# A change to a kernel

A Trainium2 kernel in Tile. Each change is traced through the code before it is run; then its result is given, and at the end why.

## The inputs

From the reference program:

~~~python
D_MODEL = 2048
BATCH = 1
SEQ = 256
DEPTH = 1
GLA_HEADS = 4
GLA_DK = 128
GLA_DV = 256
GLA_GATE_RANK = 16
GLA_GATE_NORM = 16.0
GLA_CHUNK = 64
SWA_Q_HEADS = 16
SWA_KV_HEADS = 4
SWA_GROUP = SWA_Q_HEADS // SWA_KV_HEADS
SWA_HEAD_DIM = 64
SWA_WINDOW = 128
SWA_BLOCK = 128
N_GROUPS = 4
EXPERTS_PER_GROUP = 16
N_EXPERTS = N_GROUPS * EXPERTS_PER_GROUP
EXPERT_TOP_K = 2
D_EXPERT = 256
RMS_EPS = 1e-6
GLA_QK_W = GLA_HEADS * GLA_DK
GLA_V_W = GLA_HEADS * GLA_DV
SWA_Q_W = SWA_Q_HEADS * SWA_HEAD_DIM
SWA_KV_W = SWA_KV_HEADS * SWA_HEAD_DIM
MIX_WIDTH = GLA_V_W + SWA_Q_W
IN_SPLITS = (GLA_QK_W, GLA_QK_W, GLA_V_W, GLA_V_W, GLA_GATE_RANK, SWA_Q_W, SWA_KV_W, SWA_KV_W)
IN_WIDTH = GLA_QK_W * 2 + GLA_V_W * 2 + GLA_GATE_RANK + SWA_Q_W + SWA_KV_W * 2
kernel_name = "hymba_gla_swa_sink_alibi_hmoe"
_drawn_inputs = setup_inputs
def setup_inputs(seed: int = 0) -> dict:
    key = jax.random.key(seed)
    ks = jax.random.split(key, 20)
    L, D = DEPTH, D_MODEL
    nrm = lambda k, shape, scale: jax.random.normal(k, shape, jnp.float32) * scale
    return {
        "x": nrm(ks[0], (BATCH, SEQ, D), 1.0),
        "norm_mix_g": 1.0 + nrm(ks[1], (L, D), 0.02),
        "w_in": nrm(ks[2], (L, D, IN_WIDTH), D ** -0.5),
        "w_gk_up": nrm(ks[3], (L, GLA_GATE_RANK, GLA_QK_W), GLA_GATE_RANK ** -0.5),
        "b_gk": nrm(ks[4], (L, GLA_QK_W), 0.1) + 2.0,
        "gla_norm_g": 1.0 + nrm(ks[5], (L, GLA_HEADS, GLA_DV), 0.02),
        "swa_sinks": nrm(ks[6], (L, SWA_Q_HEADS), 0.5),
        "w_out": nrm(ks[7], (L, MIX_WIDTH, D), MIX_WIDTH ** -0.5),
        "norm_ffn_g": 1.0 + nrm(ks[8], (L, D), 0.02),
        "w_group": nrm(ks[9], (L, D, N_GROUPS), D ** -0.5),
        "b_group": nrm(ks[10], (L, N_GROUPS), 0.01),
        "w_router": nrm(ks[11], (L, D, N_EXPERTS), D ** -0.5),
        "b_router": nrm(ks[12], (L, N_EXPERTS), 0.01),
        "w_gate": nrm(ks[13], (L, N_EXPERTS, D, D_EXPERT), D ** -0.5),
        "w_up": nrm(ks[14], (L, N_EXPERTS, D, D_EXPERT), D ** -0.5),
        "w_down": nrm(ks[15], (L, N_EXPERTS, D_EXPERT, D), D_EXPERT ** -0.5),
        "norm_final_g": 1.0 + nrm(ks[16], (D,), 0.02),
    }
def setup_inputs(seed=0):
    import zlib
    import numpy as np
    out = dict(_drawn_inputs(seed))
    spreads = {}
    factors = {'b_group': 8.0,
     'b_router': 10.019,
     'norm_final_g': 24.478,
     'gla_norm_g': 3.119,
     'swa_sinks': 3.733}
    for name, (base, spread) in spreads.items():
        noise = np.random.default_rng([zlib.crc32(name.encode()), seed]).standard_normal(out[name].shape)
        drawn = base * np.exp(spread * noise) if base else spread * noise
        out[name] = __import__('jax').numpy.asarray(drawn.astype(out[name].dtype))
    for name, factor in factors.items():
        out[name] = (out[name] * factor).astype(out[name].dtype)
    return out
~~~

## The kernel

This version passes the check below.

~~~python
from contextlib import ExitStack
import concourse.bass as bass
import concourse.tile as tile
from concourse import mybir
from concourse.masks import make_identity
from concourse._compat import with_exitstack
F32 = mybir.dt.float32
F32R = mybir.dt.float32r
BF16 = mybir.dt.bfloat16
U32 = mybir.dt.uint32
I32 = mybir.dt.int32
AF = mybir.ActivationFunctionType
OP = mybir.AluOpType
AX = mybir.AxisListType
PSUM = bass.MemoryType.PSUM
P = 128
T = 256
NT = T // P
D = 2048
KT = D // P
EPS = 1e-6
GH, GDK, GDV, GR, GC = 4, 128, 256, 16, 64
GATE_NORM = 16.0
SH, SKV, SHD, SW = 16, 4, 64, 128
NG, EPG, NE, DE = 4, 16, 64, 256
SLOTS = 32
EB = P // SLOTS
IW = 4624
NEG = -1.0e30
C_GQ, C_GK, C_GV, C_GR, C_GLR, C_SQ, C_SK, C_SV = 0, 512, 1024, 2048, 3072, 3088, 4112, 4368
_DBG = None
_MK = None
def mk(l):
    if _MK:
        _MK(l)
def dbg(tc, name, ap):
    if _DBG is not None:
        _DBG(tc, name, ap)
@with_exitstack
def hymba_kernel(ctx: ExitStack, tc, x, norm_mix_g, w_in, w_gk, gla_norm_g, swa_sinks, w_out, norm_ffn_g, ffn_g_route, w_route,
                 b_route, w_gate, w_up, w_down, norm_final_g, out):
    nc = tc.nc
    V, A, G, TE, SP = nc.vector, nc.scalar, nc.gpsimd, nc.tensor, nc.sync
    out = out[0]
    cst = ctx.enter_context(tc.tile_pool(name="cst", bufs=1))
    sm = ctx.enter_context(tc.tile_pool(name="sm", bufs=2))
    ps = ctx.enter_context(tc.tile_pool(name="ps", bufs=4, space=PSUM))
    def pool(name, side="left"):
        p = tc.tile_pool(name=name, bufs=1, side=side, reuse_waits="tile")
        return p, p.__enter__()
    def close(p):
        p[0].__exit__(None, None, None)
    NW1, NW2, NW3, NS, NT2 = 4, 2, 2, 3, 10
    W = {0: pool("w1")}
    pl_t2 = pool("t2")
    pl_pj = pool("pj")
    pl_acc = pool("acc", "right")
    pl_sp = pool("sp", "right")
    pl_xt = pool("xt", "right")
    def t2(shape, name, dt=F32):
        return pl_t2[1].tile(shape, dt, name=name, tag="t", bufs=NT2)
    def tg(shape, name, dt=F32):
        return pl_pj[1].tile(shape, dt, name=name, tag="g", bufs=6)
    def pacc(name, shape=(P, 512)):
        return ps.tile(list(shape), F32, name=name, tag="acc", bufs=4)
    def ptmp(name, shape=(P, 512)):
        return ps.tile(list(shape), F32, name=name, tag="tmp", bufs=4)
    def row(ap, n):
        return bass.AP(tensor=ap.tensor, offset=ap.offset, ap=[[0, P], [1, n]])
    ms = W[0][1].tile([P, 2, 8, T], F32R, name="ms", tag="w", bufs=NW1)
    G.memset(ms[:, 0, 0, 0:2].bitcast(F32), 0.0)
    msh, msl = ms[:, 0], ms[:, 1]
    acc = pl_acc[1].tile([P, NT, D], F32, name="acc")
    gmT = cst.tile([P, KT], F32, name="gmT")
    A.dma_start(gmT, norm_mix_g)
    def load_x(h):
        for t in range(NT):
            s = slice(h * (D // 2), (h + 1) * (D // 2))
            SP.dma_start(acc[:, t, s], x[t * P:(t + 1) * P, s])
    ident = cst.tile([P, P], F32, name="ident")
    make_identity(nc, ident)
    def raw(shape, name, ring=0):
        return W[ring][1].tile(shape, F32, name=name, tag="w", bufs=(NW1, NW2, NW3)[ring])
    def load_w(src, c0, n, k0, name):
        w = raw([P, 8, n], name)
        SP.dma_start(w, src[k0 * P:(k0 + 8) * P, c0:c0 + n].rearrange("(k p) c -> p k c", p=P))
        return w
    def split(w, k0, n, name):
        hl = pl_sp[1].tile([P, 2, 2, n], F32R, name=name, tag="s", bufs=NS)
        A.activation(hl[:, 0], w[:, k0:k0 + 2, :], AF.Copy)
        V.tensor_sub(hl[:, 1], w[:, k0:k0 + 2, :], hl[:, 0].bitcast(F32))
        return hl
    def passes(pt, ah, al, wh, wl, first, last):
        for i, (a, w) in enumerate(((ah, wh), (ah, wl), (al, wh))):
            TE.matmul(pt, a, w, start=first and i == 0, stop=last and i == 2)
    def product(pt, ah, al, src, c0, n, k0, first, last, name, w=None):
        if w is None:
            w = load_w(src, c0, n, k0, name)
        for q in range(4):
            hl = split(w, 2 * q, n, f"{name}s{q}")
            for t in range(NT):
                for k in range(2):
                    kk = 2 * q + k
                    s = slice(t * P, (t + 1) * P)
                    passes(pt[t], ah[:, kk, s], al[:, kk, s], hl[:, 0, k, :], hl[:, 1, k, :],
                           first and kk == 0, last and kk == 7)
    mk("xT")
    load_x(0)
    w0 = [load_w(w_in, C_GLR, 272, 0, "wig_0")]
    load_x(1)
    w0.append(load_w(w_in, C_GLR, 272, 8, "wig_1"))
    xh = pl_xt[1].tile([P, KT, T], F32R, name="xh")
    xl = pl_xt[1].tile([P, KT, T], F32R, name="xl")
    for k in range(KT):
        p = ptmp(f"pxt{k}")
        for t in range(NT):
            TE.transpose(p[:, t * P:(t + 1) * P], acc[:, t, k * P:(k + 1) * P], ident)
        A.activation(xh[:, k, :], p[:, :T], AF.Copy, scale=gmT[:, k:k + 1])
        V.scalar_tensor_tensor(xl[:, k, :], p[:, :T], gmT[:, k:k + 1], xh[:, k, :].bitcast(F32),
                               op0=OP.mult, op1=OP.subtract)
    mk("consts")
    mhalf = cst.tile([P, 8], F32, name="mhalf")
    V.memset(mhalf, -0.5)
    def rsqrt_mean(dst, ss, n, width):
        tmp = sm.tile([P, 2], F32, name="rs_tmp")
        V.tensor_scalar(tmp[:, :width], ss, 1.0 / n, EPS, op0=OP.mult, op1=OP.add)
        G.tensor_tensor(dst, tmp[:, :width], mhalf[:, :width], op=OP.pow)
    def squares(dst, src, name):
        j = t2([P, 512], name)
        A.activation(j, src, AF.Square, accum_out=dst)
    pj = pl_pj[1]
    m12 = pj.tile([P, 2 * P], F32, name="m12")
    m3 = pj.tile([P, P], F32, name="m3")
    aT = pj.tile([P, P], F32, name="aT")
    g16 = 1.0 / GATE_NORM
    G.memset(m12, 0.0)
    G.memset(m3, 0.0)
    G.memset(aT, 0.0)
    for c in range(2):
        s = slice(c * GC, (c + 1) * GC)
        G.memset(m12[s, P + c * GC:P + (c + 1) * GC], g16)
        G.affine_select(m12[s, P + c * GC:P + (c + 1) * GC], m12[s, P + c * GC:P + (c + 1) * GC],
                        pattern=[[1, GC]], compare_op=OP.is_ge, fill=0.0, base=0, channel_multiplier=-1)
        G.memset(m3[s, s], g16)
        G.affine_select(m3[s, s], m3[s, s], pattern=[[-1, GC]], compare_op=OP.is_gt, fill=0.0, base=0,
                        channel_multiplier=1)
        G.memset(aT[s, s], 1.0)
        G.affine_select(aT[s, s], aT[s, s], pattern=[[1, GC]], compare_op=OP.is_ge, fill=0.0, base=0,
                        channel_multiplier=-1)
        lo = slice(c * GC, c * GC + GC // 2)
        hi = slice(c * GC + GC // 2, (c + 1) * GC)
        V.tensor_scalar(m12[lo, s], m12[lo, P + c * GC:P + (c + 1) * GC], -g16, None, op0=OP.add)
        V.tensor_copy(m12[hi, s], m12[hi, P + c * GC:P + (c + 1) * GC])
    own = pj.tile([P, P], F32, name="own")
    G.memset(own, 1.0)
    G.affine_select(own, own, pattern=[[-1, P]], compare_op=OP.is_ge, fill=0.0, base=0, channel_multiplier=1)
    rel = pj.tile([P, P], F32, name="rel")
    G.iota(rel, pattern=[[-1, P]], base=P, channel_multiplier=1, allow_small_or_imprecise_dtypes=True)
    V.scalar_tensor_tensor(rel, own, -float(P), rel, op0=OP.mult, op1=OP.add)
    sinks = pj.tile([P, SH], F32, name="sinks")
    G.dma_start(sinks, row(swa_sinks, SH))
    gng = pj.tile([P, GH * GDV], F32, name="gng")
    G.dma_start(gng, row(gla_norm_g, GH * GDV))
    wgk = pj.tile([GR + 1, GH * GDK], F32, name="wgk")
    G.dma_start(wgk, w_gk)
    chunks = {"g": (C_GLR, 272), "s1": (C_SQ + 256, 512), "s2": (C_SQ + 768, 512), "sv": (C_SV, 256),
              "gk": (C_GK, 512), "gq": (C_GQ, 512), "r0": (C_GR, 512), "r1": (C_GR + 512, 512),
              "v0": (C_GV, 512), "v1": (C_GV + 512, 512)}
    gqk = pj.tile([P, NT, 1024], F32, name="gqk")
    gr = pj.tile([P, NT, 1024], F32, name="gr")
    sq = pj.tile([P, NT, 1024], F32, name="sq", tag="sqv", bufs=1)
    glr = pj.tile([P, NT, GR], F32, name="glr")
    glrT = pj.tile([GR + 1, T], F32, name="glrT")
    V.memset(glrT, 1.0)
    skd, sv = {}, {}
    def project(c):
        c0, n = chunks[c]
        pt = [pacc(f"pj{c}_{t}", (P, n)) for t in range(NT)]
        for half in range(2):
            product(pt, xh[:, 8 * half:8 * half + 8], xl[:, 8 * half:8 * half + 8], w_in, c0, n, 8 * half,
                    half == 0, half == 1, f"wi{c}_{half}", w0[half] if c == "g" else None)
        return pt
    def scaled(dst, src, t, r=None):
        A.activation(dst, src, AF.Copy, scale=(rx if r is None else r)[:, t:t + 1])
    def evac(c, pt):
        for t in range(NT):
            p = pt[t]
            if c == "g":
                scaled(glr[:, t, :], p[:, :GR], t)
                scaled(sq[:, t, 0:256], p[:, GR:GR + 256], t, rxs)
            elif c == "gk":
                scaled(gqk[:, t, 512:1024], p, t)
            elif c == "gq":
                scaled(gqk[:, t, 0:512], p, t, rxg)
            elif c in ("v0", "v1"):
                j = int(c[1])
                scaled(gv[:, t, j * 512:(j + 1) * 512], p, t)
            elif c in ("r0", "r1"):
                j = int(c[1])
                s = slice(j * 512, (j + 1) * 512)
                A.activation(gr[:, t, s], p, AF.Silu, scale=rx[:, t:t + 1])
                V.tensor_mul(gr[:, t, s], gr[:, t, s], gng[:, s])
            elif c == "s1":
                scaled(sq[:, t, 256:768], p, t, rxs)
            elif c == "s2":
                scaled(sq[:, t, 768:1024], p[:, 0:256], t, rxs)
                skd[t] = t2([P, SKV, 2, SHD], "skd")
                for j in range(2):
                    scaled(skd[t][:, :, j, :], p[:, 256:512].rearrange("p (k d) -> p k d", d=SHD), t)
            else:
                sv[t] = pj.tile([P, SKV * SHD], F32, name=f"sv{t}")
                scaled(sv[t], p, t)
    KD, QE, AT = {}, {}, {}
    dec = pj.tile([P, GH, 4], F32, name="dec")
    def gla_rates():
        p = ptmp("pglr")
        for t in range(NT):
            TE.transpose(p[:GR, t * P:(t + 1) * P], glr[:, t, :], ident)
        V.tensor_copy(glrT[:GR, :], p[:GR, :T])
    def gla_keys(t):
        z = ptmp(f"pz{t}")
        TE.matmul(z, glrT[:, t * P:(t + 1) * P], wgk, start=True, stop=True)
        na = t2([P, 512], "na")
        V.tensor_scalar(na, z, -1.0, None, op0=OP.mult)
        V.tensor_tensor(na, z, na, op=OP.min)
        A.activation(na, na, AF.Exp)
        A.activation(na, na, AF.Ln, bias=1.0)
        la = t2([P, 512], "la")
        V.scalar_tensor_tensor(la, z, 0.0, na, op0=OP.min, op1=OP.subtract)
        E = {}
        KI = t2([P, GH, P], "ki")
        for hp in range(2):
            E[hp] = t2([P, 2, 2, P], "e12")
            p = ptmp(f"pb{t}{hp}")
            for j in range(2):
                h = 2 * hp + j
                TE.matmul(p[:, j * 256:(j + 1) * 256], la[:, h * P:(h + 1) * P], m12, start=True, stop=True)
            p4 = p.rearrange("p (j v i) -> p j v i", j=2, v=2)
            A.activation(E[hp], p4, AF.Exp)
            A.activation(KI[:, 2 * hp:2 * hp + 2], p4[:, :, 0, :], AF.Exp, scale=-1.0)
            V.tensor_copy(dec[:, 2 * hp:2 * hp + 2, 2 * t:2 * t + 2], E[hp][:, :, 1, GC - 1::GC])
        p = ptmp(f"pd{t}")
        TE.matmul(p, m3, la, start=True, stop=True)
        KD[t] = tg([P, 512], "kd")
        A.activation(KD[t], p, AF.Exp)
        V.tensor_mul(KD[t], KD[t], gqk[:, t, 512:1024])
        p = ptmp(f"pk{t}")
        for h in range(GH):
            TE.transpose(p[:, h * P:(h + 1) * P], gqk[:, t, 512 + h * P:512 + (h + 1) * P], ident)
        V.tensor_mul(KI, p.rearrange("p (h i) -> p h i", h=GH), KI)
        p = ptmp(f"pq{t}")
        for h in range(GH):
            TE.transpose(p[:, h * P:(h + 1) * P], gqk[:, t, h * P:(h + 1) * P], ident)
        p4 = p.rearrange("p (h i) -> p h i", h=GH)
        QI = t2([P, GH, P], "qi")
        QE[t] = tg([P, GH, P], "qe")
        for hp in range(2):
            s = slice(2 * hp, 2 * hp + 2)
            V.tensor_mul(QI[:, s], p4[:, s], E[hp][:, :, 0, :])
            V.tensor_mul(QE[t][:, s], p4[:, s], E[hp][:, :, 1, :])
        p = ptmp(f"pa{t}")
        for h in range(GH):
            TE.matmul(p[:, h * P:(h + 1) * P], KI[:, h, :], QI[:, h, :], start=True, stop=True)
        AT[t] = tg([P, GH, P], "at")
        G.memset(AT[t], 0.0)
        V.copy_predicated(AT[t], aT.bitcast(U32)[:, None, :].to_broadcast([P, GH, P]),
                          p.rearrange("p (h i) -> p h i", h=GH))
    def gla_out(hp):
        S = {}
        def state(c):
            t, s = c // 2, slice((c % 2) * GC, (c % 2 + 1) * GC)
            S[c + 1] = t2([P, 2, GDV], f"S{c + 1}")
            p = ptmp(f"pkv{c}{hp}")
            for j in range(2):
                h = 2 * hp + j
                TE.matmul(p[:, j * GDV:(j + 1) * GDV], KD[t][s, h * P:(h + 1) * P],
                          gv[s, t, h * GDV:(h + 1) * GDV], start=True, stop=True)
            if c == 0:
                V.tensor_copy(S[1], p.rearrange("p (j v) -> p j v", j=2))
            else:
                for j in range(2):
                    V.scalar_tensor_tensor(S[c + 1][:, j, :], S[c][:, j, :], dec[:, 2 * hp + j, c:c + 1],
                                           p[:, j * GDV:(j + 1) * GDV], op0=OP.mult, op1=OP.add)
        def out_tile(t):
            p = ptmp(f"po{t}{hp}")
            for j in range(2):
                h = 2 * hp + j
                for c in range(2):
                    s = slice(c * GC, (c + 1) * GC)
                    o = p[s, j * GDV:(j + 1) * GDV]
                    first = t == 0 and c == 0
                    if not first:
                        TE.matmul(o, QE[t][:, h, s], S[2 * t + c][:, j, :], start=True, stop=False)
                    TE.matmul(o, AT[t][s, h, s], gv[s, t, h * GDV:(h + 1) * GDV], start=first, stop=True)
            oj = t2([P, GDV], "oj")
            sso = sm.tile([P, 2], F32, name="sso")
            for j in range(2):
                A.activation(oj, p[:, j * GDV:(j + 1) * GDV], AF.Square, accum_out=sso[:, j:j + 1])
            ro = sm.tile([P, 2], F32, name="ro")
            rsqrt_mean(ro, sso, GDV, 2)
            og = t2([P, 512], "og")
            for j in range(2):
                h = 2 * hp + j
                V.scalar_tensor_tensor(og[:, j * GDV:(j + 1) * GDV], p[:, j * GDV:(j + 1) * GDV],
                                       ro[:, j:j + 1], gr[:, t, h * GDV:(h + 1) * GDV], op0=OP.mult, op1=OP.mult)
            p = ptmp(f"pot{t}{hp}")
            for j in range(4):
                TE.transpose(p[:, j * P:(j + 1) * P], og[:, j * P:(j + 1) * P], ident)
            p3 = p.rearrange("p (k i) -> p k i", k=4)
            d = (slice(None), slice(hp * 4, hp * 4 + 4), slice(t * P, (t + 1) * P))
            A.activation(mgh[d], p3, AF.Copy)
            V.tensor_sub(mgl[d], p3, mgh[d].bitcast(F32))
        state(0)
        out_tile(0)
        state(1)
        state(2)
        out_tile(1)
    kT, qT = {}, {}
    def swa_keys():
        for t in range(NT):
            kT[t] = t2([P, SKV, P], "skT")
            p = ptmp(f"pskt{t}")
            for k in range(SKV):
                TE.transpose(p[:, k * P:(k + 1) * P], skd[t][:, k].rearrange("p j d -> p (j d)"), ident)
            A.activation(kT[t], p.rearrange("p (k i) -> p k i", k=SKV), AF.Copy)
    def swa_queries(kp):
        for t in range(NT):
            p = ptmp(f"psqt{t}{kp}")
            for j in range(4):
                TE.transpose(p[:, j * P:(j + 1) * P], sq[:, t, (kp * 4 + j) * P:(kp * 4 + j + 1) * P], ident)
            qT[t, kp] = t2([P, 4, P], "sqT")
            A.activation(qT[t, kp], p.rearrange("p (k i) -> p k i", k=4), AF.Copy)
    def swa_weights(kp, b, t, bias):
        n = f"{t}{kp}{b}"
        r = slice(b * SHD, (b + 1) * SHD)
        hs = slice(kp * 8 + b, kp * 8 + 8, 2)
        def scores(kt, name):
            p = ptmp(name)
            for m in range(4):
                TE.matmul(p[:, m * P:(m + 1) * P], qT[t, kp][r, m, :], kT[kt][r, kp * 2 + m // 2, :],
                          start=True, stop=True)
            return p.rearrange("p (h i) -> p h i", h=4)
        w = t2([P, 4, P], "sw")
        mx = sm.tile([P, 4], F32, name="smx")
        if t == 0:
            G.memset(w, NEG)
        else:
            A.activation(w, scores(0, "psp" + n), AF.Copy)
        V.copy_predicated(w, own.bitcast(U32)[:, None, :].to_broadcast([P, 4, P]), scores(t, "pso" + n))
        V.tensor_add(w, w, bias)
        V.tensor_reduce(mx, w, axis=AX.X, op=OP.max)
        V.tensor_tensor(mx, mx, sinks[:, hs], op=OP.max)
        ng = sm.tile([P, 4], F32, name="sng")
        V.tensor_scalar(ng, mx, -1.0, None, op0=OP.mult)
        es = sm.tile([P, 4], F32, name="ses")
        V.tensor_sub(es, sinks[:, hs], mx)
        A.activation(es, es, AF.Exp)
        den = sm.tile([P, 4], F32, name="sden")
        for h in range(4):
            A.activation(w[:, h, :], w[:, h, :], AF.Exp, bias=ng[:, h:h + 1], accum_out=den[:, h:h + 1])
        V.tensor_add(den, den, es)
        V.reciprocal(den, den)
        V.tensor_mul(w, w, den[:, :, None].to_broadcast([P, 4, P]))
        pp = ptmp("ppt" + n)
        for h in range(4):
            TE.transpose(pp[:, h * P:(h + 1) * P], w[:, h, :], ident)
        pT = t2([P, 4, P], "spT")
        A.activation(pT, pp.rearrange("p (h i) -> p h i", h=4), AF.Copy)
        if t == 0:
            return [(pT, t)]
        pb = t2([P, 4, P], "spB")
        G.affine_select(pb, pT, pattern=[[0, 4], [-1, P]], compare_op=OP.is_gt, fill=0.0, base=0,
                        channel_multiplier=1)
        G.affine_select(pT, pT, pattern=[[0, 4], [1, P]], compare_op=OP.is_ge, fill=0.0, base=0,
                        channel_multiplier=-1)
        return [(pb, 0), (pT, 1)]
    def swa(kp):
        bias = {}
        for b in range(2):
            bias[b] = t2([P, 4, P], "sbias")
            for m in range(4):
                G.tensor_scalar(bias[b][:, m, :], rel, -(2.0 ** (-8.0 * (kp * 8 + 2 * m + b + 1) / SH)), 0.0,
                                op0=OP.mult, op1=OP.add)
        for t in range(NT):
            parts = [swa_weights(kp, b, t, bias[b]) for b in range(2)]
            pv = ptmp(f"ppv{t}{kp}")
            for b in range(2):
                r = slice(b * SHD, (b + 1) * SHD)
                for g in range(2):
                    kv = kp * 2 + g
                    for i, (pr, kt) in enumerate(parts[b]):
                        TE.matmul(pv[r, g * 256:(g + 1) * 256], sv[kt][:, kv * SHD:(kv + 1) * SHD],
                                  pr[:, 2 * g:2 * g + 2, :], start=(i == 0), stop=(i == len(parts[b]) - 1))
            d = (slice(None), slice(kp * 4, kp * 4 + 4), slice(t * P, (t + 1) * P))
            p3 = pv.rearrange("p (a i) -> p a i", a=4)
            A.activation(msh[d], p3, AF.Copy)
            V.tensor_sub(msl[d], p3, msh[d].bitcast(F32))
    mk("proj_s")
    pg = project("g")
    ssq = cst.tile([P, NT, 4], F32, name="ssq")
    for t in range(NT):
        for q in range(4):
            squares(ssq[:, t, q:q + 1], acc[:, t, q * 512:(q + 1) * 512], "jx")
    ssx = cst.tile([P, NT], F32, name="ssx")
    V.tensor_reduce(ssx, ssq, axis=AX.X, op=OP.add)
    rx = cst.tile([P, NT], F32, name="rx")
    rsqrt_mean(rx, ssx, D, NT)
    rxg = cst.tile([P, NT], F32, name="rxg")
    V.tensor_scalar(rxg, rx, GDK ** -0.5, None, op0=OP.mult)
    rxs = cst.tile([P, NT], F32, name="rxs")
    V.tensor_scalar(rxs, rx, SHD ** -0.5, None, op0=OP.mult)
    evac("g", pg)
    for c in ("s1", "s2", "sv"):
        evac(c, project(c))
    mk("gla_rates")
    gla_rates()
    mk("swa_keys")
    swa_keys()
    mk("swa_queries0")
    swa_queries(0)
    mk("swa0")
    swa(0)
    mk("proj_gk")
    evac("gk", project("gk"))
    mk("swa_queries1")
    swa_queries(1)
    mk("swa1")
    swa(1)
    mk("proj_gq")
    evac("gq", project("gq"))
    mk("gla_keys0")
    gla_keys(0)
    mk("gla_keys1")
    gla_keys(1)
    mk("proj_r0")
    evac("r0", project("r0"))
    mk("proj_r1")
    evac("r1", project("r1"))
    gv = pj.tile([P, NT, 1024], F32, name="gv", tag="sqv", bufs=1)
    mk("proj_v0")
    evac("v0", project("v0"))
    mk("proj_v1")
    last = project("v1")
    close(pl_xt)
    pl_mg = pool("mg", "right")
    mgh = pl_mg[1].tile([P, 8, T], F32R, name="mgh")
    mgl = pl_mg[1].tile([P, 8, T], F32R, name="mgl")
    mk("gla_out0")
    gla_out(0)
    evac("v1", last)
    mk("gla_out1")
    gla_out(1)
    close(pl_pj)
    def out_chunk(half, cc, mh, ml):
        pt = [pacc(f"po{half}{cc}_{t}") for t in range(NT)]
        product(pt, mh, ml, w_out, cc * 512, 512, 8 - 8 * half, True, True, f"wo{half}{cc}")
        for t in range(NT):
            a = acc[:, t, cc * 512:(cc + 1) * 512]
            V.tensor_add(a, a, pt[t])
    mk("wout0")
    for cc in range(4):
        out_chunk(0, cc, msh, msl)
    mk("late")
    pl_rt = pool("rt")
    rt = pl_rt[1]
    pl_hg = pool("hg")
    W[1] = pool("w2")
    hgp = pl_hg[1].tile([P, NT, KT, P], F32, name="hgp")
    gT = rt.tile([P, KT], F32, name="gT")
    G.dma_start(gT, norm_ffn_g.rearrange("(p k) -> p k", k=KT))
    gR = rt.tile([P, 16], F32, name="gR")
    G.dma_start(gR, ffn_g_route)
    wr = rt.tile([P, 16, NG + NE], F32, name="wr")
    G.dma_start(wr, w_route)
    V.tensor_mul(wr, wr, gR[:, :, None].to_broadcast([P, 16, NG + NE]))
    brt = rt.tile([P, NG + NE], F32, name="brt")
    G.dma_start(brt, row(b_route, NG + NE))
    lg = [ptmp(f"plg{t}") for t in range(NT)]
    ssq2 = rt.tile([P, NT, 4], F32, name="ssq2")
    for cc in range(4):
        mk(f"wout1_{cc}")
        out_chunk(1, cc, mgh, mgl)
        mk(f"rt_{cc}")
        for t in range(NT):
            a = acc[:, t, cc * 512:(cc + 1) * 512]
            squares(ssq2[:, t, cc:cc + 1], a, "j2")
            hc = t2([P, 4, P], "hc")
            V.tensor_copy(hc.rearrange("t g (j p) -> t (g j) p", p=32), a.rearrange("t (p k) -> t k p", k=KT))
            G.tensor_copy(hgp[:, t, :, cc * 32:(cc + 1) * 32], hc.rearrange("t g (j p) -> t (g j) p", p=32))
            p = ptmp(f"phg{cc}{t}")
            for g in range(4):
                TE.transpose(p[:, g * P:(g + 1) * P], hc[:, g, :], ident)
            hT = t2([P, 4, P], "hT")
            A.activation(hT, p.rearrange("p (g i) -> p g i", g=4), AF.Copy)
            for g in range(4):
                TE.matmul(lg[t][:, :NG + NE], hT[:, g, :], wr[:, cc * 4 + g, :], start=(cc == 0 and g == 0),
                          stop=(cc == 3 and g == 3))
    for t in range(NT): dbg(tc, f"h{t}", acc[:, t])
    close(pl_mg)
    close(pl_sp)
    W[2] = pool("w3", "right")
    pl_mo = pool("mo", "right")
    mk("routing")
    ssh = rt.tile([P, NT], F32, name="ssh")
    V.tensor_reduce(ssh, ssq2, axis=AX.X, op=OP.add)
    rh = rt.tile([P, NT], F32, name="rh")
    rsqrt_mean(rh, ssh, D, NT)
    L = t2([P, NT, NG + NE], "L")
    for t in range(NT):
        V.scalar_tensor_tensor(L[:, t, :], lg[t][:, :NG + NE], rh[:, t:t + 1], brt, op0=OP.mult, op1=OP.add)
    gl = L[:, :, 0:NG]
    el = L[:, :, NG:]
    dbg(tc, "L", L.rearrange("p t e -> p (t e)"))
    gmx = rt.tile([P, NT], F32, name="gmx")
    V.tensor_reduce(gmx, gl, axis=AX.X, op=OP.max)
    gmb = gmx[:, :, None].to_broadcast([P, NT, NG])
    r4 = rt.tile([P, NT, NG], F32, name="r4")
    for g in range(NG):
        V.memset(r4[:, :, g:g + 1], float(NG - g))
    oh4 = rt.tile([P, NT, NG], F32, name="oh4")
    V.tensor_tensor(oh4, gl, gmb, op=OP.is_equal)
    V.tensor_mul(oh4, oh4, r4)
    wm = rt.tile([P, NT], F32, name="wm")
    V.tensor_reduce(wm, oh4, axis=AX.X, op=OP.max)
    V.tensor_tensor(oh4, r4, wm[:, :, None].to_broadcast([P, NT, NG]), op=OP.is_equal)
    ge = rt.tile([P, NT, NG], F32, name="ge")
    V.tensor_sub(ge, gl, gmb)
    A.activation(ge, ge, AF.Exp)
    gp = rt.tile([P, NT], F32, name="gp")
    V.tensor_reduce(gp, ge, axis=AX.X, op=OP.add)
    V.reciprocal(gp, gp)
    pen = rt.tile([P, NT, NG], F32, name="pen")
    V.tensor_scalar(pen, oh4, -1.0, -NEG, op0=OP.add, op1=OP.mult)
    em = t2([P, NT, NE], "em")
    V.tensor_tensor(em.rearrange("p t (g e) -> p t g e", g=NG), el.rearrange("p t (g e) -> p t g e", g=NG),
                    pen[:, :, :, None].to_broadcast([P, NT, NG, EPG]), op=OP.add)
    m8 = rt.tile([P, NT, 8], F32, name="m8")
    i8 = rt.tile([P, NT, 8], U32, name="i8")
    for t in range(NT):
        V.max(m8[:, t, :], em[:, t, :])
        V.max_index(i8[:, t, :], m8[:, t, :], em[:, t, :])
    idx = rt.tile([P, NT, 2], F32, name="idx")
    V.tensor_copy(idx, i8[:, :, 0:2])
    e2 = rt.tile([P, NT], F32, name="e2")
    V.tensor_sub(e2, m8[:, :, 1], m8[:, :, 0])
    A.activation(e2, e2, AF.Exp)
    cw = rt.tile([P, NT, 2], F32, name="cw")
    V.tensor_scalar(cw[:, :, 1], e2, 1.0, None, op0=OP.add)
    V.reciprocal(cw[:, :, 1], cw[:, :, 1])
    V.tensor_mul(cw[:, :, 0], cw[:, :, 1], gp)
    V.tensor_mul(cw[:, :, 1], cw[:, :, 0], e2)
    io = rt.tile([P, NE], F32, name="io")
    G.iota(io, pattern=[[1, NE]], base=0, channel_multiplier=0, allow_small_or_imprecise_dtypes=True)
    A1 = t2([P, NT, 2, NE], "A1")
    C1 = t2([P, NT, 2, NE], "C1")
    for t in range(NT):
        for j in range(2):
            V.tensor_scalar(A1[:, t, j, :], io, idx[:, t, j:j + 1], None, op0=OP.is_equal)
            V.tensor_scalar(C1[:, t, j, :], io, idx[:, t, j:j + 1], cw[:, t, j:j + 1], op0=OP.is_equal, op1=OP.mult)
    As = t2([P, NT, NE], "As")
    Cs = rt.tile([P, NT, NE], F32, name="Cs")
    V.tensor_add(As, A1[:, :, 0, :], A1[:, :, 1, :])
    V.tensor_add(Cs, C1[:, :, 0, :], C1[:, :, 1, :])
    Ab = rt.tile([P, NT, NE], BF16, name="Ab")
    V.tensor_copy(Ab, As)
    before = rt.tile([P, P], BF16, name="before")
    G.memset(before, 1.0)
    G.affine_select(before, before, pattern=[[1, P]], compare_op=OP.is_gt, fill=0.0, base=0, channel_multiplier=-1)
    ones = rt.tile([P, P], BF16, name="ones")
    G.memset(ones, 1.0)
    pp = ptmp("ppos")
    TE.matmul(pp[:, 0:NE], before, Ab[:, 0, :], start=True, stop=True)
    TE.matmul(pp[:, NE:2 * NE], ones, Ab[:, 0, :], start=True, stop=False)
    TE.matmul(pp[:, NE:2 * NE], before, Ab[:, 1, :], start=False, stop=True)
    pos = rt.tile([P, NT, NE], F32, name="pos")
    V.scalar_tensor_tensor(pos, pp[:, :NT * NE].rearrange("p (t e) -> p t e", t=NT), 1.0, As, op0=OP.add, op1=OP.mult)
    dbg(tc, "pos", pos.rearrange("p t e -> p (t e)"))
    dbg(tc, "Cs", Cs.rearrange("p t e -> p (t e)"))
    mk("over")
    pn = ptmp("pcnt")
    for t in range(NT):
        TE.matmul(pn[:NE, :P], Ab[:, t, :], ones, start=(t == 0), stop=(t == NT - 1))
    more = t2([NE, P], "more")
    V.tensor_scalar(more, pn[:NE, :P], float(SLOTS), None, op0=OP.is_gt)
    for m in range(2, T // SLOTS):
        V.scalar_tensor_tensor(more, pn[:NE, :P], float(m * SLOTS), more, op0=OP.is_gt, op1=OP.add)
    moreb = t2([NE, P], "moreb", BF16)
    V.tensor_copy(moreb, more)
    upto = rt.tile([NE, NE], BF16, name="upto")
    G.memset(upto, 1.0)
    G.affine_select(upto, upto, pattern=[[1, NE]], compare_op=OP.is_ge, fill=0.0, base=0, channel_multiplier=-1)
    pe = ptmp("pend")
    TE.matmul(pe[:, 0:NE], moreb, before[:NE, :NE], start=True, stop=True)
    TE.matmul(pe[:, NE:2 * NE], moreb, upto, start=True, stop=True)
    span = rt.tile([P, 2, NE], F32, name="span")
    V.tensor_copy(span, pe[:, :2 * NE].rearrange("p (j e) -> p j e", j=2))
    nmore = rt.tile([P, 1], I32, name="nmore")
    V.tensor_copy(nmore, span[:, 1, NE - 1:NE])
    turn = rt.tile([P, 1], F32, name="turn")
    V.memset(turn, 0.0)
    mk("moe")
    iosl = rt.tile([P, SLOTS], F32, name="iosl")
    G.iota(iosl, pattern=[[1, SLOTS]], base=1, channel_multiplier=0, allow_small_or_imprecise_dtypes=True)
    id4 = rt.tile([P, SLOTS], F32, name="id4")
    G.memset(id4, 0.0)
    for j in range(4):
        G.affine_select(id4, id4, pattern=[[-1, SLOTS]], compare_op=OP.not_equal, fill=1.0, base=-j * SLOTS,
                        channel_multiplier=1)
    mo = pl_mo[1].tile([P, 2, 4, 256], F32, name="mo")
    hn = [0]
    XT, OC, Y4 = {}, {}, {}
    GB = 2
    GS = GB * SLOTS
    def gather(b):
        w4 = mo[:, b % 2].rearrange("p a b -> p (a b)")
        oh = w4[:, 0:NT * GS].rearrange("p (t e s) -> p t e s", t=NT, e=GB)
        e0 = b * GB
        for t in range(NT):
            V.tensor_tensor(oh[:, t], iosl[:, None, :].to_broadcast([P, GB, SLOTS]),
                            pos[:, t, e0:e0 + GB, None].to_broadcast([P, GB, SLOTS]), op=OP.is_equal)
            V.tensor_scalar(oh[:, t], oh[:, t], rh[:, t:t + 1], None, op0=OP.mult)
        XT[b] = [t2([P, 8, GS], f"XT{b}") for _ in range(2)]
        for kg in range(2):
            p = ptmp(f"pxg{b}_{kg}")
            for j in range(8):
                for t in range(NT):
                    TE.matmul(p[:, j * GS:(j + 1) * GS], hgp[:, t, kg * 8 + j, :],
                              oh[:, t].rearrange("p e s -> p (e s)"), start=(t == 0), stop=(t == NT - 1))
            V.tensor_tensor(XT[b][kg], p.rearrange("p (k i) -> p k i", k=8),
                            gT[:, kg * 8:kg * 8 + 8, None].to_broadcast([P, 8, GS]), op=OP.mult)
    def places(b):
        w4 = mo[:, b % 2].rearrange("p a b -> p (a b)")
        oc = w4[:, 128:128 + NT * P].rearrange("p (t e s) -> p t e s", t=NT, e=EB)
        e0 = b * EB
        for t in range(NT):
            V.tensor_tensor(oc[:, t], iosl[:, None, :].to_broadcast([P, EB, SLOTS]),
                            pos[:, t, e0:e0 + EB, None].to_broadcast([P, EB, SLOTS]), op=OP.is_equal)
            V.tensor_tensor(oc[:, t], oc[:, t], Cs[:, t, e0:e0 + EB, None].to_broadcast([P, EB, SLOTS]), op=OP.mult)
        p = ptmp(f"poc{b}")
        for t in range(NT):
            TE.transpose(p[:, t * P:(t + 1) * P], oc[:, t].rearrange("p e s -> p (e s)"), ident)
        OC[b] = w4[:, 384:640].rearrange("p (t i) -> p t i", t=NT)
        A.activation(OC[b], p[:, :T].rearrange("p (t i) -> p t i", t=NT), AF.Copy)
    rings = [0] * NW1 + [1] * NW2 + [2] * NW3
    nth = [0]
    def loads(e, n):
        ws = []
        for src, k in ((w_gate, KT), (w_up, KT), (w_down, 2)):
            w = raw([P, k, DE * KT // k], f"w{len(ws)}_{n}", rings[nth[0] % len(rings)])
            nth[0] += 1
            SP.dma_start(w, src[bass.ds(e, 1)].rearrange("o (p k) f -> (o p) k f", k=k))
            ws.append(w)
        return ws
    def expert(XTe, wg, wu, wd, y4, slot, n):
        gu = pacc("pgu" + n)
        for xw, w in enumerate((wg, wu)):
            for i in range(4):
                for j in range(4):
                    TE.matmul(gu[j * 32:(j + 1) * 32, xw * DE:(xw + 1) * DE], XTe(4 * j + i), w[:, 4 * j + i, :],
                              start=(i == 0), stop=(i == 3), tile_position=(0, j * 32))
        gs = t2([P, 2, 2, P], "gs")
        A.activation(gs, gu.rearrange("q (x p f) -> q x f p", x=2, f=2), AF.Copy)
        pt = ptmp("pgt" + n)
        for xw in range(2):
            for f in range(2):
                c = (xw * 2 + f) * SLOTS
                TE.matmul(pt[:, c:c + SLOTS], gs[:, xw, f, :], id4, start=True, stop=True)
        hs = mo[:, hn[0] % 2, 3, 0:64].rearrange("p (f s) -> p f s", f=2)
        hn[0] += 1
        pt4 = pt[:, :4 * SLOTS].rearrange("p (x f s) -> p x f s", x=2, f=2)
        A.activation(hs, pt4[:, 0], AF.Silu)
        V.tensor_mul(hs, hs, pt4[:, 1])
        y = pacc("py" + n)
        for f in range(2):
            for j in range(4):
                TE.matmul(y[j * 32:(j + 1) * 32, :], hs[:, f, :], wd[:, f, j * 512:(j + 1) * 512],
                          start=(f == 0), stop=(f == 1), tile_position=(0, j * 32))
        for j in range(4):
            d = y4[j][slot * 32:(slot + 1) * 32, :]
            if j % 2:
                V.tensor_copy(d, y[j * 32:(j + 1) * 32, :])
            else:
                A.activation(d, y[j * 32:(j + 1) * 32, :], AF.Copy)
    def combine(y4, oc, n):
        for t in range(NT):
            for cc in range(4):
                p = pacc(f"pc{n}_{cc}{t}")
                TE.matmul(p, oc[:, t, :], y4[cc], start=True, stop=True)
                a = acc[:, t, cc * 512:(cc + 1) * 512]
                V.tensor_add(a, a, p)
    def xslice(b, s):
        return lambda k: XT[b][k // 8][:, k % 8, s * SLOTS:(s + 1) * SLOTS]
    mk("gather0")
    gather(0)
    for e in range(NE):
        mk(f"e{e}")
        b, s = divmod(e, EB)
        if s == 0:
            Y4[b] = [t2([P, 512], "Y") for _ in range(4)]
        w = loads(e, str(e))
        expert(xslice(e // GB, e % GB), *w, Y4[b], s, str(e))
        if e % GB == 0 and e + GB < NE:
            gather(e // GB + 1)
        if s == 1:
            places(b)
        if s == EB - 1:
            combine(Y4[b], OC[b], str(b))
    mk('overflow')
    nreg = nc.values_load(nmore[0:1, 0:1], min_val=0, max_val=2 * T // SLOTS)
    with tc.For_i(0, nreg, 1):
        sel = rt.tile([P, NE], F32, name="osel", bufs=2)
        V.tensor_scalar(sel, span[:, 1, :], turn, None, op0=OP.is_gt)
        V.scalar_tensor_tensor(sel, span[:, 0, :], turn, sel, op0=OP.is_le, op1=OP.mult)
        one = rt.tile([P, 8], F32, name="oone", bufs=2)
        oj = rt.tile([P, NE], F32, name="ojunk", bufs=2)
        def pick(src, d):
            V.scalar_tensor_tensor(oj, src, 1.0, sel, op0=OP.mult, op1=OP.mult, accum_out=one[:, d:d + 1])
        pick(io, 0)
        pick(span[:, 0, :], 1)
        for t in range(NT):
            pick(pos[:, t, :], 2 + t)
            pick(Cs[:, t, :], 4 + t)
        ei = rt.tile([P, 1], I32, name="oei", bufs=2)
        V.tensor_copy(ei, one[:, 0:1])
        ev = nc.values_load(ei[0:1, 0:1], engines=[mybir.EngineType.SP], min_val=0, max_val=NE - 1)
        V.tensor_scalar(one[:, 6:7], turn, one[:, 1:2], 1.0, op0=OP.subtract, op1=OP.add)
        oh = rt.tile([P, NT, SLOTS], F32, name="ooh", bufs=2)
        oc = rt.tile([P, NT, SLOTS], F32, name="ooc", bufs=2)
        for t in range(NT):
            V.scalar_tensor_tensor(one[:, 2 + t:3 + t], one[:, 6:7], -float(SLOTS), one[:, 2 + t:3 + t],
                                   op0=OP.mult, op1=OP.add)
            V.tensor_scalar(oc[:, t], iosl, one[:, 2 + t:3 + t], one[:, 4 + t:5 + t], op0=OP.is_equal, op1=OP.mult)
            V.tensor_scalar(oh[:, t], iosl, one[:, 2 + t:3 + t], rh[:, t:t + 1], op0=OP.is_equal, op1=OP.mult)
        xto = t2([P, KT, SLOTS], "oxt")
        p = ptmp("opx")
        for k in range(KT):
            for t in range(NT):
                TE.matmul(p[:, k * SLOTS:(k + 1) * SLOTS], hgp[:, t, k, :], oh[:, t], start=(t == 0), stop=(t == NT - 1))
        V.tensor_tensor(xto, p.rearrange("p (k s) -> p k s", k=KT), gT[:, :, None].to_broadcast([P, KT, SLOTS]),
                        op=OP.mult)
        p = ptmp("opc")
        for t in range(NT):
            TE.transpose(p[:SLOTS, t * P:(t + 1) * P], oc[:, t], ident)
        oct_ = t2([SLOTS, NT, P], "ooct")
        A.activation(oct_, p[:SLOTS, :T].rearrange("p (t i) -> p t i", t=NT), AF.Copy)
        w = loads(ev, "o")
        y4 = [t2([P, 512], "oY") for _ in range(4)]
        expert(lambda k: xto[:, k, :], *w, y4, 0, "o")
        combine([y[:SLOTS] for y in y4], oct_, "o")
        V.tensor_scalar(turn, turn, 1.0, None, op0=OP.add)
    mk("final")
    gfn = [t2([P, 512], "gfn") for _ in range(4)]
    for q in range(4):
        G.dma_start(gfn[q], row(norm_final_g[q * 512:(q + 1) * 512], 512))
    for t in range(NT):
        ssf = sm.tile([P, 4], F32, name="ssf")
        for q in range(4):
            squares(ssf[:, q:q + 1], acc[:, t, q * 512:(q + 1) * 512], "jf")
        sf = sm.tile([P, 1], F32, name="sf")
        V.tensor_reduce(sf, ssf, axis=AX.X, op=OP.add)
        rf = sm.tile([P, 1], F32, name="rf")
        rsqrt_mean(rf, sf, D, 1)
        for q in range(4):
            a = acc[:, t, q * 512:(q + 1) * 512]
            V.scalar_tensor_tensor(a, a, rf, gfn[q], op0=OP.mult, op1=OP.mult)
            SP.dma_start(out[t * P:(t + 1) * P, q * 512:(q + 1) * 512], a)
    for p in (pl_mo, W[2], pl_acc, W[1], pl_hg, pl_rt, pl_t2, W[0]):
        close(p)
_OUTS = [((1, 256, 2048), "float32")]
def _layout(i):
    import numpy as np
    i = {k: np.ascontiguousarray(v) for k, v in i.items()}
    route = np.concatenate([i["w_group"][0], i["w_router"][0]], axis=1)
    route = route.reshape(4, 32, 4, 4, NG + NE).transpose(3, 1, 0, 2, 4).reshape(P, 16, NG + NE)
    return {
        "x": i["x"][0],
        "norm_mix_g": i["norm_mix_g"][0].reshape(KT, P).T,
        "w_in": i["w_in"][0],
        "w_gk": np.concatenate([i["w_gk_up"][0], i["b_gk"]], axis=0),
        "gla_norm_g": i["gla_norm_g"].reshape(-1),
        "swa_sinks": i["swa_sinks"][0],
        "w_out": i["w_out"][0],
        "norm_ffn_g": i["norm_ffn_g"][0],
        "ffn_g_route": i["norm_ffn_g"][0].reshape(4, 32, 4, 4).transpose(3, 1, 0, 2).reshape(P, 16),
        "w_route": route,
        "b_route": np.concatenate([i["b_group"][0], i["b_router"][0]]),
        "w_gate": i["w_gate"][0],
        "w_up": i["w_up"][0],
        "w_down": i["w_down"][0],
        "norm_final_g": i["norm_final_g"],
    }
def kernel(**inputs):
    import numpy as _np
    import concourse.bacc as _bacc
    import concourse.tile as _tile
    from concourse import mybir as _mybir
    from concourse.bass_utils import run_bass_kernel_spmd as _run
    nc = _bacc.Bacc("TRN2", target_bir_lowering=False, num_devices=1)
    arrays, args = {}, []
    for name, a in _layout(inputs).items():
        a = _np.ascontiguousarray(a)
        arrays[f"in_{name}_dram"] = a
        args.append(nc.dram_tensor(f"in_{name}_dram", a.shape, _mybir.dt.from_np(a.dtype), kind="ExternalInput").ap())
    for i, (shape, dtype) in enumerate(_OUTS):
        dt = _mybir.dt.from_np(_np.dtype(dtype))
        args.append(nc.dram_tensor(f"out_{i}_dram", shape, dt, kind="ExternalOutput").ap())
    with _tile.TileContext(nc) as tc:
        hymba_kernel(tc, *args)
    r = _run(nc, [arrays], core_ids=[0])
    got = tuple(r.results[0][f"out_{i}_dram"] for i in range(len(_OUTS)))
    return got[0]
~~~

## The check

Each version is built for the chip and then run in the instruction-level simulator with its race detector on. The run must end, and the outputs must be finite and agree with the reference within bounds. A version can fail by a data race, a semaphore race, a deadlock, NaN or inf, wrong values, a read of memory that it has not written, or a refusal by the build. The simulator fills memory that was never written with NaN and refuses most reads of bytes that still belong to an earlier tile. Tile gives a tile its slot at its first write; tiles of one tag take their slots in the order in which the code first writes them, while other ready work may be reordered; a deadlock over slots is found when the kernel is built.

## Change 1, to the kernel above

~~~diff
--- before.py
+++ after.py
@@ -50,17 +50,19 @@
         return p, p.__enter__()
     def close(p):
         p[0].__exit__(None, None, None)
-    NW1, NW2, NW3, NS, NT2 = 4, 2, 2, 3, 10
+    NW1, NW2, NW3, NW4, N8, N2, N2F = 4, 1, 2, 1, 3, 6, 4
     W = {0: pool("w1")}
     pl_t2 = pool("t2")
     pl_pj = pool("pj")
     pl_acc = pool("acc", "right")
-    pl_sp = pool("sp", "right")
+    pl_u8 = pool("u8", "right")
     pl_xt = pool("xt", "right")
     def t2(shape, name, dt=F32):
-        return pl_t2[1].tile(shape, dt, name=name, tag="t", bufs=NT2)
+        return pl_t2[1].tile(shape, dt, name=name, tag="t", bufs=N2)
     def tg(shape, name, dt=F32):
-        return pl_pj[1].tile(shape, dt, name=name, tag="g", bufs=6)
+        return pl_pj[1].tile(shape, dt, name=name, tag="g", bufs=10)
+    def u8(shape, name, dt=F32):
+        return pl_u8[1].tile(shape, dt, name=name, tag="u", bufs=N8)
     def pacc(name, shape=(P, 512)):
         return ps.tile(list(shape), F32, name=name, tag="acc", bufs=4)
     def ptmp(name, shape=(P, 512)):
@@ -80,13 +82,13 @@
     ident = cst.tile([P, P], F32, name="ident")
     make_identity(nc, ident)
     def raw(shape, name, ring=0):
-        return W[ring][1].tile(shape, F32, name=name, tag="w", bufs=(NW1, NW2, NW3)[ring])
+        return W[ring][1].tile(shape, F32, name=name, tag="w", bufs=(NW1, NW2, NW3, NW4)[ring])
     def load_w(src, c0, n, k0, name):
         w = raw([P, 8, n], name)
         SP.dma_start(w, src[k0 * P:(k0 + 8) * P, c0:c0 + n].rearrange("(k p) c -> p k c", p=P))
         return w
     def split(w, k0, n, name):
-        hl = pl_sp[1].tile([P, 2, 2, n], F32R, name=name, tag="s", bufs=NS)
+        hl = u8([P, 2, 2, n], name, F32R)
         A.activation(hl[:, 0], w[:, k0:k0 + 2, :], AF.Copy)
         V.tensor_sub(hl[:, 1], w[:, k0:k0 + 2, :], hl[:, 0].bitcast(F32))
         return hl
@@ -115,7 +117,7 @@
         p = ptmp(f"pxt{k}")
         for t in range(NT):
             TE.transpose(p[:, t * P:(t + 1) * P], acc[:, t, k * P:(k + 1) * P], ident)
-        A.activation(xh[:, k, :], p[:, :T], AF.Copy, scale=gmT[:, k:k + 1])
+        xe = A.activation(xh[:, k, :], p[:, :T], AF.Copy, scale=gmT[:, k:k + 1])
         V.scalar_tensor_tensor(xl[:, k, :], p[:, :T], gmT[:, k:k + 1], xh[:, k, :].bitcast(F32),
                                op0=OP.mult, op1=OP.subtract)
     mk("consts")
@@ -398,7 +400,8 @@
     mk("proj_s")
     pg = project("g")
     ssq = cst.tile([P, NT, 4], F32, name="ssq")
-    for t in range(NT):
+    with tc.issue_after(xe.ins):
+      for t in range(NT):
         for q in range(4):
             squares(ssq[:, t, q:q + 1], acc[:, t, q * 512:(q + 1) * 512], "jx")
     ssx = cst.tile([P, NT], F32, name="ssx")
@@ -442,6 +445,7 @@
     mk("proj_v1")
     last = project("v1")
     close(pl_xt)
+    W[1] = pool("w2", "right")
     pl_mg = pool("mg", "right")
     mgh = pl_mg[1].tile([P, 8, T], F32R, name="mgh")
     mgl = pl_mg[1].tile([P, 8, T], F32R, name="mgl")
@@ -464,13 +468,14 @@
     pl_rt = pool("rt")
     rt = pl_rt[1]
     pl_hg = pool("hg")
-    W[1] = pool("w2")
+    W[2] = pool("w3")
+    pl_wr = pool("wr", "right")
     hgp = pl_hg[1].tile([P, NT, KT, P], F32, name="hgp")
     gT = rt.tile([P, KT], F32, name="gT")
     G.dma_start(gT, norm_ffn_g.rearrange("(p k) -> p k", k=KT))
     gR = rt.tile([P, 16], F32, name="gR")
     G.dma_start(gR, ffn_g_route)
-    wr = rt.tile([P, 16, NG + NE], F32, name="wr")
+    wr = pl_wr[1].tile([P, 16, NG + NE], F32, name="wr")
     G.dma_start(wr, w_route)
     V.tensor_mul(wr, wr, gR[:, :, None].to_broadcast([P, 16, NG + NE]))
     brt = rt.tile([P, NG + NE], F32, name="brt")
@@ -496,10 +501,9 @@
                 TE.matmul(lg[t][:, :NG + NE], hT[:, g, :], wr[:, cc * 4 + g, :], start=(cc == 0 and g == 0),
                           stop=(cc == 3 and g == 3))
     for t in range(NT): dbg(tc, f"h{t}", acc[:, t])
+    close(pl_wr)
     close(pl_mg)
-    close(pl_sp)
-    W[2] = pool("w3", "right")
-    pl_mo = pool("mo", "right")
+    W[3] = pool("w4", "right")
     mk("routing")
     ssh = rt.tile([P, NT], F32, name="ssh")
     V.tensor_reduce(ssh, ssq2, axis=AX.X, op=OP.add)
@@ -606,10 +610,10 @@
     for j in range(4):
         G.affine_select(id4, id4, pattern=[[-1, SLOTS]], compare_op=OP.not_equal, fill=1.0, base=-j * SLOTS,
                         channel_multiplier=1)
-    mo = pl_mo[1].tile([P, 2, 4, 256], F32, name="mo")
+    mo = u8([P, 2, 4, 256], "mo")
     hn = [0]
     XT, OC, Y4 = {}, {}, {}
-    GB = 2
+    GB = EB
     GS = GB * SLOTS
     def gather(b):
         w4 = mo[:, b % 2].rearrange("p a b -> p (a b)")
@@ -619,18 +623,19 @@
             V.tensor_tensor(oh[:, t], iosl[:, None, :].to_broadcast([P, GB, SLOTS]),
                             pos[:, t, e0:e0 + GB, None].to_broadcast([P, GB, SLOTS]), op=OP.is_equal)
             V.tensor_scalar(oh[:, t], oh[:, t], rh[:, t:t + 1], None, op0=OP.mult)
-        XT[b] = [t2([P, 8, GS], f"XT{b}") for _ in range(2)]
-        for kg in range(2):
+        XT[b] = u8([P, KT, GS], f"XT{b}")
+        for kg in range(4):
             p = ptmp(f"pxg{b}_{kg}")
-            for j in range(8):
+            for j in range(4):
                 for t in range(NT):
-                    TE.matmul(p[:, j * GS:(j + 1) * GS], hgp[:, t, kg * 8 + j, :],
+                    TE.matmul(p[:, j * GS:(j + 1) * GS], hgp[:, t, kg * 4 + j, :],
                               oh[:, t].rearrange("p e s -> p (e s)"), start=(t == 0), stop=(t == NT - 1))
-            V.tensor_tensor(XT[b][kg], p.rearrange("p (k i) -> p k i", k=8),
-                            gT[:, kg * 8:kg * 8 + 8, None].to_broadcast([P, 8, GS]), op=OP.mult)
+            k4 = slice(kg * 4, kg * 4 + 4)
+            V.tensor_tensor(XT[b][:, k4, :], p.rearrange("p (k i) -> p k i", k=4),
+                            gT[:, k4, None].to_broadcast([P, 4, GS]), op=OP.mult)
     def places(b):
         w4 = mo[:, b % 2].rearrange("p a b -> p (a b)")
-        oc = w4[:, 128:128 + NT * P].rearrange("p (t e s) -> p t e s", t=NT, e=EB)
+        oc = w4[:, 256:256 + NT * P].rearrange("p (t e s) -> p t e s", t=NT, e=EB)
         e0 = b * EB
         for t in range(NT):
             V.tensor_tensor(oc[:, t], iosl[:, None, :].to_broadcast([P, EB, SLOTS]),
@@ -639,9 +644,9 @@
         p = ptmp(f"poc{b}")
         for t in range(NT):
             TE.transpose(p[:, t * P:(t + 1) * P], oc[:, t].rearrange("p e s -> p (e s)"), ident)
-        OC[b] = w4[:, 384:640].rearrange("p (t i) -> p t i", t=NT)
+        OC[b] = w4[:, 512:768].rearrange("p (t i) -> p t i", t=NT)
         A.activation(OC[b], p[:, :T].rearrange("p (t i) -> p t i", t=NT), AF.Copy)
-    rings = [0] * NW1 + [1] * NW2 + [2] * NW3
+    rings = [0] * NW1 + [1] * NW2 + [2] * NW3 + [3] * NW4
     nth = [0]
     def loads(e, n):
         ws = []
@@ -689,7 +694,7 @@
                 a = acc[:, t, cc * 512:(cc + 1) * 512]
                 V.tensor_add(a, a, p)
     def xslice(b, s):
-        return lambda k: XT[b][k // 8][:, k % 8, s * SLOTS:(s + 1) * SLOTS]
+        return lambda k: XT[b][:, k, s * SLOTS:(s + 1) * SLOTS]
     mk("gather0")
     gather(0)
     for e in range(NE):
@@ -699,9 +704,9 @@
             Y4[b] = [t2([P, 512], "Y") for _ in range(4)]
         w = loads(e, str(e))
         expert(xslice(e // GB, e % GB), *w, Y4[b], s, str(e))
-        if e % GB == 0 and e + GB < NE:
-            gather(e // GB + 1)
-        if s == 1:
+        if s == 1 and b + 1 < NE // EB:
+            gather(b + 1)
+        if s == 2:
             places(b)
         if s == EB - 1:
             combine(Y4[b], OC[b], str(b))
@@ -764,7 +769,7 @@
             a = acc[:, t, q * 512:(q + 1) * 512]
             V.scalar_tensor_tensor(a, a, rf, gfn[q], op0=OP.mult, op1=OP.mult)
             SP.dma_start(out[t * P:(t + 1) * P, q * 512:(q + 1) * 512], a)
-    for p in (pl_mo, W[2], pl_acc, W[1], pl_hg, pl_rt, pl_t2, W[0]):
+    for p in (W[3], W[1], pl_u8, pl_acc, W[2], pl_hg, pl_rt, pl_t2, W[0]):
         close(p)
 _OUTS = [((1, 256, 2048), "float32")]
 def _layout(i):
~~~

### Trace

1. Hunks in order.
 - Constants: tag "t" goes from 10 slots to `N2` = 6. Tag "g" goes from 6 to 10. Pool `sp` becomes `u8`, tag "u", 3 slots. `NW2` goes 2→1, and `NW4` = 1 is new. `N2F` has no use.
 - `raw`, `split`: a fourth ring is added, and split tiles come from `u8`.
 - `xe` keeps the last evacuating activation. `squares` over `acc` sit under `tc.issue_after(xe.ins)`.
 - `W[1]` opens on the right before `mg`. `W[2]` opens on the left, `wr` gets its own right pool, and `W[3]` opens after `wr` and `mg` close.
 - `mo` becomes a "u" tile. `GB` = 4, and `XT[b]` is one "u" tile [P,16,128].
 - `places` offsets move to 256 and 512. `rings` gains a 3.
 - `gather(b + 1)` runs at s == 1 and `places` at s == 2. The closing order changes.

2. Pool stacking. The right side holds acc, u8, xt. xt closes, then w2, mg and wr open; wr and mg close, and w4 opens. Final closes on the right: `W[3], W[1], pl_u8, pl_acc`; on the left: `W[2], pl_hg, pl_rt, pl_t2, W[0]`. Each side is last-in first-out. This closes.

3. Space in the first phase. "t" shrinks by 4·2 KiB and "g" grows by 4·2 KiB; u8 is 3·8 KiB, as `sp` was. The sum is unchanged.

4. Space in the late phase, bytes per partition.
 - Left: w1 65536, t 12288, hg 16384, w3 32768 = 126976.
 - Right: acc 16384, u8 24576, w2 16384, mg 16384, wr 4352 = 78080.
 - With 32-byte padding: cst 768 (ident 512, gmT 64, six of 32). sm is ten names × 2 × 32 = 640.
 - rt: gT, gR, brt 416; ten small tiles 320; m8, i8 128; idx, e2, cw 96; io 256; Cs 512; Ab, before, ones 768; pos 512; upto 128; span 512; nmore, turn 64; iosl, id4 256; the doubled loop tiles 512+64+512+64+512+512 = 2176. That makes 6144.
 - Total: 126976 + 78080 + 768 + 640 + 6144 = 212608. The Trainium skill's SBUF page gives about 208 KiB usable, which is 212992. It fits with 384 bytes left, on a figure the page itself marks approximate. After wr and mg close, w4's 16384 replaces 20736, so the peak is the late phase.

5. `mo` layout in one half of 1024 floats. oh is NT·GS = 2·128 = 256 floats at 0:256. oc is 256:512, OC is 512:768, hs is 768:832. There is no overlap. Half b % 2 is rewritten by gather(b+2), after block b's combine in program order, and Tile orders those accesses. Closed.

6. Gather with GB = 4. p holds 4·128 = 512 fp32, one bank. kg = 0..3 covers k = 0..15. `xslice(e // GB, e % GB)` gives block e // 4 and column slice s·32, and `XT[b][:, k, ...]` matches. gather(b+1) comes at s == 1 for b = 0..14, so XT[15] exists before e = 60. `places` at s == 2 precedes `combine` at s == 3. Values agree.

7. Tag "u" with 3 slots. The split tiles end with the w_out products. mo is first written in gather(0) through oh, then XT0, XT1: three live. XT2 is first written at e = 5, after XT0's last read at e = 3. No cycle.

8. `issue_after(xe.ins)`. The squares run on ScalarE, like xe, and read `acc` after the transposes. The edge points from earlier to later code, and xe depends on nothing in the squares. Closed.

9. Tag "t" with 6 slots: do the live tiles fit everywhere? No hunk moves a tile from `t2` to `tg`. `tg` is still called only for "kd", "qe", "at", two each, so six of its ten slots are ever used at once. Meanwhile `kT[t] = t2([P, SKV, P], "skT")` and `qT[t, kp] = t2([P, 4, P], "sqT")` stay in "t". Walk the first SWA pass.
 - evac("s2") writes skd[0], skd[1].
 - `swa_keys` writes kT[0], kT[1]; skd then has no more readers. Live: 2.
 - `swa_queries(0)` writes qT[0,0], qT[1,0]. Live: 4.
 - `swa(0)` writes `bias[b] = t2([P, 4, P], "sbias")` for b = 0, 1. Live: 6, all slots.
 - `swa_weights(0, 0, 0, ...)` then takes `w = t2([P, 4, P], "sw")`, first written by `G.memset(w, NEG)`. It is the seventh.

10. Can any of the six be released without w?
 - kT[0], kT[1] are read by `scores` in swa(1), whose qT[t,1] come later in tag "t" than w. Held.
 - qT[1,0] is read by the t = 1 scores. These are PSUM "tmp" tiles first written after ppt000, whose transposes read w. Held.
 - qT[0,0] is read at b = 0 and b = 1. The b = 0 score, pso000, needs no w, but the b = 1 score, pso001, follows ppt000 in tag "tmp". ppt000 is first written by `TE.transpose(pp[:, h * P:(h + 1) * P], w[:, h, :], ident)`. Held.
 - bias[0] is read by `V.tensor_add(w, w, bias)` with w itself, and again at t = 1. bias[1] likewise waits on the next "sw". Both held.
 Every release waits on w, and w waits on a release. Reordering ready work cannot help, because first writes within one tag keep code order.

11. Check of the count against the passing 10. At t = 1, b = 1 the passing version holds kT 2, qT[1,0] 1, bias 2, the pT/pB pair of b = 0 2, then w and pT with pB to come. That is at most 10, so it fits. Six slots would need the four kT/qT tiles to live elsewhere; "g" grew by exactly four, yet nothing was moved there.

12. Other "t" users. gla_keys: la, KI, E0, E1, QI plus na is six at most, with na done before KI. Experts: four Y and gs make five. Overflow: oxt, ooct, gs, then four oY; oxt is released after the gate/up matmuls, so the seventh gets a slot. These fit; only SWA does not.

13. Ranking. The space sum fits narrowly and is the only rival that the build could raise earlier. The slot cycle of steps 9 and 10 holds on every schedule and is met before anything runs. The forecast is a deadlock over tag "t" at the first `sw` tile, found while building.

Verdict before the run: it deadlocks (chance of passing: 3 in 100).

### Result

The version deadlocked.

~~~text
DeadlockException: Deadlock detected!
Tile sw_812 (needed by I-814, InstMemset from kernel.py::348) is waiting for a slot of tag 't' of pool 't2' (bufs=6); all of that tag's slots are held by sbias_802, sbias_807, skT_774, skT_781, sqT_793, sqT_800.
Tile gv_1784 (needed by I-1911, InstActivation from kernel.py::186) is waiting for a slot of tag 'sqv' of pool 'pj' (bufs=1); all of that tag's slots are held by sq_220.
Tile wo03_2389 (needed by I-2390, InstDMACopy from kernel.py::88) is waiting for a slot of tag 'w' of pool 'w1' (bufs=4); all of that tag's slots are held by ms_82, wo00_2191, wo01_2257, wo02_2323.
Tile wo00s3_2238 (needed by I-2239, InstActivation from kernel.py::92) is waiting for a slot of tag 'u' of pool 'u8' (bufs=3); all of that tag's slots are held by wo00s0_2193, wo00s1_2208, wo00s2_2223.
Tile w0_4_3368 (needed by I-3369, InstDMACopy from kernel.py::656) is waiting for a slot of tag 'w' of pool 'w2' (bufs=1); all of that tag's slots are held by w1_1_3106.
If the tiles on a line above must be live at the same time, raise bufs= for their tag or give some of them another tag.
  line 812, in kernel: with _tile.TileContext(nc) as tc:
~~~

## Trying a fix

Steps 9 and 10 already found it: tile sw_812 is the seventh wanted of tag 't' (bufs=6), and the holders sbias_802, sbias_807, skT_774, skT_781, sqT_793 and sqT_800 are step 9's six. `N2` = 6 set it off; keys and queries belong in the grown tag "g".

~~~diff
--- before.py
+++ after.py
@@ -321,5 +321,5 @@
     def swa_keys():
         for t in range(NT):
-            kT[t] = t2([P, SKV, P], "skT")
+            kT[t] = tg([P, SKV, P], "skT")
             p = ptmp(f"pskt{t}")
             for k in range(SKV):
@@ -331,5 +331,5 @@
             for j in range(4):
                 TE.transpose(p[:, j * P:(j + 1) * P], sq[:, t, (kp * 4 + j) * P:(kp * 4 + j + 1) * P], ident)
-            qT[t, kp] = t2([P, 4, P], "sqT")
+            qT[t, kp] = tg([P, 4, P], "sqT")
             A.activation(qT[t, kp], p.rearrange("p (k i) -> p k i", k=4), AF.Copy)
     def swa_weights(kp, b, t, bias):
~~~

Tag "t" then peaks at exactly six in `swa`: two biases and two pT/pB pairs, each w being freed once transposed. Tag "g" receives twelve tiles over ten slots; the eleventh, qe of t = 1, can take the slot of a finished first-pass query. No pool grows. The risk is the late space total of 212608 bytes against an approximate 212992, plus any slot fault hidden in the untested expert phase; both look smaller than the cure. Chance of passing: 85 in 100.

The patched version passed the check.

The run confirms that the patched version builds and gives right values in the simulator; it was not run on a chip. The patch cures the fault, gives up no part of the change, and shows no further place to mend; neither edit was tested alone. The forecast's "peaks at exactly six in `swa`: two biases and two pT/pB pairs" is false: when the second pair is written, neither bias has a reader left.

## Why change 1 failed

The rule, from the account of Tile under "The check", is that tiles of one tag are first written in code order, so no later tile of that tag can be first written ahead of one that waits for a slot. A slot is freed only after its tile's last access, read or write, which must not stand behind that wait. Before the change `NT2` = 10 protected these lines, leaving room for `w` beside the long-lived keys, queries and biases.

On a chip. The build stops while the instructions are being ordered, so no program exists and nothing reaches a chip.

The trace in hindsight. Steps 9 and 10 decided it, and they hold.

Step 11 is false in "bias 2" at t = 1, b = 1. bias[0] was last read at b = 0, so one bias is held, and seven tiles are live there as w is written, not ten. Its "Six slots would need the four kT/qT tiles to live elsewhere" also overstates: with kT alone moved, two qT, two bias, w and pT make six (not run).

The bytes of step 4 recount to 212608. The patched version keeps the same slot counts and builds, so the space doubt closes. The pool order, gather layout and "u" rotation of steps 2, 5, 6 and 7 stand in that version too.

To carry over. When a change cuts a tag's slot count, check at the allocation calls which long-lived tiles were really moved to another tag, then count the tiles still held each time a further one of the reduced tag is first written.
